# A change to a kernel

A Trainium2 kernel in Tile. Each change is traced through the code before it is run; then its result is given, and at the end why.

## The reference

~~~python
import jax, jax.numpy as jnp
from jax import lax
import numpy as np
D_MODEL = 2048
BATCH = 1
SEQ = 256
DEPTH = 1
MIX_WIDTH = D_MODEL
FOURIER_WIDTH = D_MODEL // 4
FOURIER_GROUPS = 4
FOURIER_GROUP_DIM = FOURIER_WIDTH // FOURIER_GROUPS
RWKV_WIDTH = MIX_WIDTH - FOURIER_WIDTH
RWKV_HEAD_DIM = 64
RWKV_HEADS = RWKV_WIDTH // RWKV_HEAD_DIM
DECAY_LORA = 64
ICLR_LORA = 64
GATE_LORA = 224
D_FF = -(-8 * D_MODEL // (3 * 256)) * 256
ALPHA = (2.0 * DEPTH) ** 0.25
BETA = (8.0 * DEPTH) ** -0.25
LN_EPS = 1e-5
GN_EPS = 64e-5
F_OFF = 0
R_OFF = F_OFF + FOURIER_WIDTH
K_OFF = R_OFF + RWKV_WIDTH
V_OFF = K_OFF + RWKV_WIDTH
G_OFF = V_OFF + RWKV_WIDTH
WF_OFF = G_OFF + GATE_LORA
WB_OFF = WF_OFF + DECAY_LORA
AF_OFF = WB_OFF + DECAY_LORA
AB_OFF = AF_OFF + ICLR_LORA
IN_COLS = AB_OFF + ICLR_LORA
SHIFT_COLS = IN_COLS - R_OFF
kernel_name = "fnet_rwkv7_hybrid_deepnorm_block"
def _layernorm(x, g, b):
    xf = x.astype(jnp.float32)
    mu = jnp.mean(xf, -1, keepdims=True)
    var = jnp.mean(jnp.square(xf - mu), -1, keepdims=True)
    return ((xf - mu) * lax.rsqrt(var + LN_EPS)).astype(x.dtype) * g + b
def _centred_shift(p):
    z = jnp.zeros_like(p[:, :1])
    prev = jnp.concatenate([z, p[:, :-1]], axis=1)
    nxt = jnp.concatenate([p[:, 1:], z], axis=1)
    return 0.5 * (prev + nxt)
def _fourier_mixer(u):
    B, S, _ = u.shape
    ug = u.reshape(B, S, FOURIER_GROUPS, FOURIER_GROUP_DIM).astype(jnp.float32)
    f = jnp.fft.fft2(ug, axes=(1, 3), norm="ortho").real
    return f.reshape(B, S, FOURIER_WIDTH).astype(u.dtype)
def _wkv_scan(r, w, k, v, a, b):
    Bn, H2, N = r.shape[1:]
    def step(state, inp):
        r_t, w_t, k_t, v_t, a_t, b_t = inp
        sa = jnp.einsum('bhij,bhj->bhi', state, a_t)
        state = (state * w_t[:, :, None, :] + sa[..., None] * b_t[:, :, None, :]
                 + v_t[..., None] * k_t[:, :, None, :])
        y_t = jnp.einsum('bhij,bhj->bhi', state, r_t)
        return state, y_t
    s0 = jnp.zeros((Bn, H2, N, N), jnp.float32)
    _, y = lax.scan(step, s0, (r, w, k, v, a, b))
    return y
def _rwkv7_bidir(p, mu_shift, w_up_f, w_up_b, w0_f, w0_b, a_up_f, a_up_b, a0_f, a0_b,
                 g_up, k_k, k_a, r_k, lnx_g, lnx_b):
    B, S, _ = p.shape
    H, N = RWKV_HEADS, RWKV_HEAD_DIM
    p = p + (_centred_shift(p) - p) * mu_shift
    o = lambda off, n: p[..., off - R_OFF: off - R_OFF + n]
    r, k, v = o(R_OFF, RWKV_WIDTH), o(K_OFF, RWKV_WIDTH), o(V_OFF, RWKV_WIDTH)
    g = jax.nn.sigmoid(o(G_OFF, GATE_LORA)) @ g_up
    def decay(wd, up, w0):
        wl = -jax.nn.softplus(-(w0 + jnp.tanh(wd) @ up)) - 0.5
        return jnp.exp(-jnp.exp(wl.astype(jnp.float32)))
    w_f = decay(o(WF_OFF, DECAY_LORA), w_up_f, w0_f)
    w_b = decay(o(WB_OFF, DECAY_LORA), w_up_b, w0_b)
    a_f = jax.nn.sigmoid(a0_f + o(AF_OFF, ICLR_LORA) @ a_up_f)
    a_b = jax.nn.sigmoid(a0_b + o(AB_OFF, ICLR_LORA) @ a_up_b)
    heads = lambda t: t.reshape(B, S, H, N)
    kk = heads(k * k_k).astype(jnp.float32)
    kk = kk / jnp.maximum(jnp.linalg.norm(kk, axis=-1, keepdims=True), 1e-12)
    k_f = k * (1.0 + (a_f - 1.0) * k_a)
    k_b = k * (1.0 + (a_b - 1.0) * k_a)
    flip = lambda t: jnp.flip(t, axis=1)
    f32 = lambda t: heads(t).astype(jnp.float32)
    def both(tf, tb):
        return jnp.swapaxes(jnp.concatenate([tf, flip(tb)], axis=2), 0, 1)
    y = _wkv_scan(both(f32(r), f32(r)), both(f32(w_f), f32(w_b)), both(f32(k_f), f32(k_b)),
                  both(f32(v), f32(v)), both(-kk, -kk),
                  both(kk * f32(a_f), kk * f32(a_b)))
    y = jnp.swapaxes(y, 0, 1)
    y = y[:, :, :H] + flip(y[:, :, H:])
    mu = jnp.mean(y, -1, keepdims=True)
    var = jnp.mean(jnp.square(y - mu), -1, keepdims=True)
    y = ((y - mu) * lax.rsqrt(var + GN_EPS)).reshape(B, S, RWKV_WIDTH).astype(p.dtype)
    y = y * lnx_g + lnx_b
    bonus = jnp.sum(heads(r) * heads(k_f + k_b) * r_k, -1, keepdims=True) * heads(v)
    return (y + bonus.reshape(B, S, RWKV_WIDTH)) * g
def setup_inputs(seed: int = 0) -> dict:
    key = jax.random.key(seed)
    ks = iter(jax.random.split(key, 32))
    L, D, RW = DEPTH, D_MODEL, RWKV_WIDTH
    nrm = lambda shape, scale: jax.random.normal(next(ks), shape, jnp.float32) * scale
    uni = lambda shape, lo, hi: jax.random.uniform(next(ks), shape, jnp.float32, lo, hi)
    x = nrm((BATCH, SEQ, D), 1.0)
    w_in = nrm((L, D, IN_COLS), D ** -0.5)
    w_in = w_in.at[:, :, V_OFF:V_OFF + RW].multiply(BETA)
    return {
        "x": x,
        "w_in": w_in,
        "mu_shift": uni((L, SHIFT_COLS), 0.0, 1.0),
        "w_up_f": nrm((L, DECAY_LORA, RW), 0.1 * DECAY_LORA ** -0.5),
        "w_up_b": nrm((L, DECAY_LORA, RW), 0.1 * DECAY_LORA ** -0.5),
        "w0_f": uni((L, RW), -5.0, 0.0),
        "w0_b": uni((L, RW), -5.0, 0.0),
        "a_up_f": nrm((L, ICLR_LORA, RW), ICLR_LORA ** -0.5),
        "a_up_b": nrm((L, ICLR_LORA, RW), ICLR_LORA ** -0.5),
        "a0_f": nrm((L, RW), 0.1),
        "a0_b": nrm((L, RW), 0.1),
        "g_up": nrm((L, GATE_LORA, RW), GATE_LORA ** -0.5),
        "k_k": 0.85 + nrm((L, RW), 0.02),
        "k_a": 1.0 + nrm((L, RW), 0.02),
        "r_k": nrm((L, RWKV_HEADS, RWKV_HEAD_DIM), 0.1),
        "lnx_g": 1.0 + nrm((L, RW), 0.02),
        "lnx_b": nrm((L, RW), 0.02),
        "w_out": nrm((L, MIX_WIDTH, D), BETA * MIX_WIDTH ** -0.5),
        "ln1_g": 1.0 + nrm((L, D), 0.02),
        "ln1_b": nrm((L, D), 0.02),
        "w_ffn_gate": nrm((L, D, D_FF), BETA * D ** -0.5),
        "w_ffn_up": nrm((L, D, D_FF), BETA * D ** -0.5),
        "w_ffn_down": nrm((L, D_FF, D), BETA * D_FF ** -0.5),
        "ln2_g": 1.0 + nrm((L, D), 0.02),
        "ln2_b": nrm((L, D), 0.02),
    }
def reference(x, w_in, mu_shift, w_up_f, w_up_b, w0_f, w0_b, a_up_f, a_up_b, a0_f, a0_b,
              g_up, k_k, k_a, r_k, lnx_g, lnx_b, w_out, ln1_g, ln1_b,
              w_ffn_gate, w_ffn_up, w_ffn_down, ln2_g, ln2_b):
    for l in range(DEPTH):
        proj = jnp.einsum('bsd,dc->bsc', x, w_in[l])
        y_fourier = _fourier_mixer(proj[..., F_OFF:R_OFF])
        y_rwkv = _rwkv7_bidir(proj[..., R_OFF:], mu_shift[l], w_up_f[l], w_up_b[l],
                              w0_f[l], w0_b[l], a_up_f[l], a_up_b[l], a0_f[l], a0_b[l],
                              g_up[l], k_k[l], k_a[l], r_k[l], lnx_g[l], lnx_b[l])
        mix = jnp.einsum('bsc,cd->bsd', jnp.concatenate([y_fourier, y_rwkv], -1), w_out[l])
        h = _layernorm(ALPHA * x + mix, ln1_g[l], ln1_b[l])
        ff = jax.nn.silu(h @ w_ffn_gate[l]) * (h @ w_ffn_up[l])
        x = _layernorm(ALPHA * h + ff @ w_ffn_down[l], ln2_g[l], ln2_b[l])
    return x
_drawn_inputs = setup_inputs
def setup_inputs(seed=0):
    import zlib
    import numpy as np
    out = dict(_drawn_inputs(seed))
    spreads = {}
    factors = {'w_up_f': 8.0,
     'w_up_b': 8.0,
     'a0_f': 8.0,
     'a0_b': 8.0,
     'k_k': 40.883,
     'k_a': 8.0,
     'lnx_g': 23.048,
     'lnx_b': 24.503,
     'ln1_g': 7.65,
     'ln1_b': 7.864,
     'ln2_g': 8.277,
     'ln2_b': 8.183}
    for name, (base, spread) in spreads.items():
        noise = np.random.default_rng([zlib.crc32(name.encode()), seed]).standard_normal(out[name].shape)
        drawn = base * np.exp(spread * noise) if base else spread * noise
        out[name] = __import__('jax').numpy.asarray(drawn.astype(out[name].dtype))
    for name, factor in factors.items():
        out[name] = (out[name] * factor).astype(out[name].dtype)
    return out
~~~

## The kernel

This version passes the check below. Parts that the changes do not touch are left out, as marked.

~~~python
import heapq
import math
from contextlib import ExitStack, contextmanager
import numpy as np
import concourse.bass as bass
import concourse.tile as tile
from concourse import mybir
F32 = mybir.dt.float32
F32R = mybir.dt.float32r
AF = mybir.ActivationFunctionType
OP = mybir.AluOpType
PSUM = bass.MemoryType.PSUM
D = 2048
S = 256
KD = D // 128
FW = 512
RW = 1536
NPAIR = RW // 128
DFF = 5632
FT = DFF // 128
ALPHA = 2.0 ** 0.25
LN_EPS = 1e-5
GN_EPS = 64e-5
C1 = -0.5 * math.exp(-0.5)
T_W, T_A, T_G0, T_G1 = 0, 1, 2, 3
T_F = 4
T_R = 8
T_K = 20
T_V = 32
NT = 44
V_MU = 0
# ... lines 32 to 35 left out
V_KK = V_A0B + 12
V_KA = V_KK + 12
V_RK = V_KA + 12
V_LG = V_RK + 12
V_LB = V_LG + 12
NV = V_LB + 12
def view(t, off, dims, parts=None):
    base = t if parts is None else t[parts[0]:parts[1]]
    return bass.AP(tensor=base.tensor, offset=base.offset + off, ap=[list(base.ap[0])] + [list(d) for d in dims])
class Queue:
    def __init__(self, prog, name, engine):
        self.prog, self.name, self.engine = prog, name, engine
    def __getattr__(self, method):
        return lambda *a, **k: self.prog.add(self, method, a, k)
class Program:
    def __init__(self, nc):
        self.nc = nc
        self.ops, self.tiles, self.bias, self.fusing = [], {}, 0, None
        self.act, self.dve, self.pool = Queue(self, "act", nc.scalar), Queue(self, "dve", nc.vector), Queue(self, "pool", nc.gpsimd)
        self.pe, self.sp = Queue(self, "pe", nc.tensor), Queue(self, "sp", nc.sync)
    @contextmanager
    def ahead(self, n):
        self.bias, old = n, self.bias
        yield
        self.bias = old
    @contextmanager
    def fused(self):
        self.fusing = len(self.ops)
        yield
        self.fusing = None
    @contextmanager
    def together(self):
        n = len(self.ops)
        yield
        group = [k for k in range(n, len(self.ops)) if self.ops[k]["q"] is self.pe]
        preds = sorted({p for k in group for p in self.ops[k]["preds"] if p < n})
        for k in group:
            self.ops[k]["preds"] = preds + [p for p in self.ops[k]["preds"] if p >= n]
    @staticmethod
    def region(ap):
        dims, t = [list(d) for d in ap.ap], ap.tensor
        if bass.MemoryType.PSUM in str(t._space):
# ... lines 78 to 101 left out
    @staticmethod
    def count(ap):
        n = 1
        for _, k in list(ap.ap)[1:]:
            n *= k
        return n
    def cost(self, eng, method, outs, ins, k, args):
        n = max(self.count(x) for x in outs + ins)
        psum = any(bass.MemoryType.PSUM in str(x.tensor._space) for x in outs + ins if hasattr(x.tensor, "_space"))
        ptrs = sum(1 for x in ins if self.count(x) == 1) if n > 1 else 0
        if eng == "pe":
            n, m = self.count(outs[0]), self.count(ins[0])
            if ins[0].dtype == F32R:
                return max(107, n / 2.4 + 3)
            if method == "transpose":
                return 109 if m == 128 and ins[0].ap[0][1] == 128 else 56
            return max(m, n) * 4 / 2.4 * (1.0 if max(m, n) > 64 else 0.76) + 3 if m != 32 else 30
        if eng == "act":
            return 54 + 0.833 * n + 93 * ptrs + (40 if not psum else 0)
        if eng == "pool":
            return (40 if method == "memset" else 147) + (0.9 if method == "memset" else 2.15) * n + 150 * ptrs
        if eng == "sp":
            return max(500, 4 * self.count(outs[0]) * list(outs[0].ap)[0][1] / 360)
        if method == "reciprocal":
            return 65 + 6.5 * n
        half = method in ("tensor_copy", "tensor_scalar") and not psum
        return 69 + (0.52 if half else 1.04) * n + 60 * ptrs
    @staticmethod
    def mode(out, a):
        return a.ap[0][1], 128 if a.ap[0][1] == 128 and out.ap[0][1] > 64 else out.ap[0][1]
    def add(self, queue, method, args, kw):
        aps = [x for x in list(args) + list(kw.values()) if hasattr(x, "tensor") and hasattr(x, "ap")]
        outs = [kw["out"]] if "out" in kw else aps[:1]
        ins = [x for x in aps if x is not outs[0]]
# ... lines 136 to 169 left out
    LAT = ((143, 131, 159, 270, 124), (128, 127, 155, 256, 120), (75, 74, 102, 250, 67), (197, 200, 200, 0, 190),
           (1900, 1900, 1900, 2000, 1900))
    TICK = 10240 / 3
    TILING, TABLE = 11000.0, 3000.0
    def clock(self, t, c, rows):
        left, now = c, t
        while left > 1e-9:
            k = int(now // self.TICK)
            rate = 1.0 if self.columns.get(k - 1, 0) >= 3060 else 0.5
            d = min(left / rate, (k + 1) * self.TICK - now + 1e-6)
            self.columns[k] = self.columns.get(k, 0) + d * rate * 2.4 * rows
            left -= d * rate
            now += d
        return now - t
# ... lines 184 to 260 left out
class Ring:
    def __init__(self, pool, name, shape, n, dt=F32):
        self.tiles, self.at = [pool.tile(shape, dt, name=f"{name}{j}", tag=f"{name}{j}", bufs=1) for j in range(n)], 0
    def next(self):
        self.at += 1
        return self.tiles[(self.at - 1) % len(self.tiles)]
HEAD = ((0, 64), (64, 128))
INCL = (0, [[261, 2], [65, 4], [1, 64]])
EXCL = (1, [[259, 2], [65, 4], [1, 64]])
AHEAD = 1e6
ORDER = (2, 3, 4, 5, 6, 0, 1, 7)
FOURIER = 0
APART = 2
TRIES = [(w, h) for w in (10, 20, 35, 50, 70, 100, 150) for h in (0, 250, 500, 1000, 1500, 2000, 3000)]
def body(ctx, tc, i, out):
    nc = tc.nc
    pr = Program(nc)
    act, dve, pool, pe, sp = pr.act, pr.dve, pr.pool, pr.pe, pr.sp
    ctx.enter_context(tc.manual_schedule())
    consts = ctx.enter_context(tc.tile_pool(name="consts", bufs=1))
    psum = ctx.enter_context(tc.tile_pool(name="psum", bufs=1, space=PSUM))
    dram = ctx.enter_context(tc.tile_pool(name="dram", bufs=1, space=bass.MemoryType.DRAM))
# ... lines 283 to 286 left out
    mm, sc, ch = (Ring(psum, n, [128, 512], k) for n, k in (("mm", 2), ("sc", 2), ("ch", 3)))
# ... lines 288 to 291 left out
    ybank = Ring(psum, "yb", [128, 512], 1)
    def weights(src, spare=[]):
        raw = raws.next()
        sp.dma_start(out=raw, in_=src)
        parts = []
        for j in range(2):
            hi, lo = spare.pop() if spare else (his.next(), los.next())
            half = raw[:, j * 512:(j + 1) * 512]
            act.copy(hi, half)
            dve.tensor_tensor(lo, half, hi.bitcast(F32), op=OP.subtract)
            parts.append((hi, lo))
        return parts
    def products(acc, parts, k0, src):
        for k in range(4 * len(parts)):
            (hi, lo), ks = parts[k // 4], slice(k % 4 * 128, k % 4 * 128 + 128)
            pe.matmul(acc, hi[:, ks], src[:, k0 + k, :], start=k0 + k == 0, stop=False)
            pe.matmul(acc[:, S:2 * S], lo[:, ks], src[:, k0 + k, 0:S], start=False, stop=k0 + k == 15)
    def const(name, shape):
        t = consts.tile(shape, F32, name=name)
        sp.dma_start(out=t, in_=i[name])
        return t
    def col(base, j):
        return vec[:, base + j:base + j + 1]
    ws = Ring(consts, "w", [128, 2, 2, 4, 128], 3)
    mx = mixer.enter_context(tc.tile_pool(name="mx", bufs=1))
    xT = consts.tile([128, KD, 2 * S], F32R, name="xT")
    first = [mm.next(), mm.next()]
    with pr.ahead(AHEAD):
        for q in range(4):
            for j in range(2):
                n, k = 2 * q + j, slice(4 * q + 2 * j, 4 * q + 2 * j + 2)
                raw = raws.next()
                sp.dma_start(out=raw[:, 0:512], in_=i["xT"][q][:, j * 512:(j + 1) * 512])
                sp.dma_start(out=raw[:, 512:1024], in_=i["w_in"][(T_W, T_A)[j], q // 2][:, q % 2 * 512:(q % 2 + 1) * 512])
                v, w = raw[:, 0:512].rearrange("p (k s) -> p k s", s=S), raw[:, 512:1024]
                hi, lo = xT[:, k, 0:S], xT[:, k, S:2 * S]
                act.copy(hi, v)
                dve.tensor_tensor(lo, v, hi.bitcast(F32), op=OP.subtract)
                if j == 0:
                    parts = []
                wh, wl = his.next(), los.next()
                act.copy(wh, w)
                dve.tensor_tensor(wl, w, wh.bitcast(F32), op=OP.subtract)
                parts.append((wh, wl))
            for acc, part in zip(first, parts):
                products(acc, [part], 4 * q, xT)
    vec = const("vec", [128, NV])
    hmu = consts.tile([128, 44], F32, name="hmu")
    omm = consts.tile([128, 44], F32, name="omm")
    dve.tensor_scalar(hmu, vec[:, V_MU:V_MU + 44], 0.5, None, op0=OP.mult)
    dve.tensor_scalar(omm, vec[:, V_MU:V_MU + 44], -1.0, 1.0, op0=OP.mult, op1=OP.add)
    hw0 = consts.tile([128, 48], F32, name="hw0")
    dve.tensor_scalar(hw0, vec[:, V_W0F:V_W0F + 48], 0.5, None, op0=OP.mult)
    hka = consts.tile([128, 12], F32, name="hka")
    omka = consts.tile([128, 12], F32, name="omka")
    dve.tensor_scalar(hka, vec[:, V_KA:V_KA + 12], 0.5, None, op0=OP.mult)
    dve.tensor_scalar(omka, vec[:, V_KA:V_KA + 12], -0.5, 1.0, op0=OP.mult, op1=OP.add)
    eps = consts.tile([128, 2], F32, name="eps")
    dve.memset(eps[:, 0:1], LN_EPS)
    dve.memset(eps[:, 1:2], GN_EPS)
    def project(wsrc, tl, src):
        if first:
            return first.pop(0)
        acc = mm.next()
        for h in range(2):
            products(acc, weights(wsrc[tl, h]), 8 * h, src)
        return acc
    def ring(name, shape, n, dt=F32):
        return Ring(mx, name, shape, n, dt)
    pps = ring("pp", [128, S + 2], 2)
    pss = ring("ps", [128, S], 1)
    for t in pps.tiles:
        pool.memset(t[:, 0:S + 2:S + 1], 0.0)
    def evac(acc, dst):
        act.copy(dst, acc[:, S:2 * S])
        dve.tensor_tensor(dst, acc[:, 0:S], dst, op=OP.add)
    def shifted(tl, dst):
        acc = project(i["w_in"], tl, xT)
        p, s = pps.next(), pss.next()
        evac(acc, p[:, 1:S + 1])
        dve.tensor_tensor(s, p[:, 0:S], p[:, 2:S + 2], op=OP.add)
        act.activation(dst, p[:, 1:S + 1], AF.Copy, scale=omm[:, tl:tl + 1])
        dve.scalar_tensor_tensor(dst, s, hmu[:, tl:tl + 1], dst, op0=OP.mult, op1=OP.add)
    lora = mx.tile([128, 2, S], F32, name="lora")
    low = mx.tile([128, 2, 2, S], F32R, name="low")
    for j, tl in enumerate((T_W, T_A)):
        t = lora[:, j, :]
        shifted(tl, t)
        if tl == T_W:
            act.activation(t, t, AF.Tanh)
        for d in range(2):
            (a0, a1), (b0, b1) = HEAD[d], HEAD[1 - d]
            act.copy(low[a0:a1, d, j, :], t[a0:a1])
            dve.tensor_tensor(low[b0:b1, d, j, :], t[a0:a1], low[a0:a1, d, j, :].bitcast(F32), op=OP.subtract)
    for j, tl in enumerate((T_G0, T_G1)):
        t = lora[:, j, :]
        shifted(tl, t)
        act.activation(t, t, AF.Tanh, scale=0.5)
        dve.tensor_scalar(t, t, 0.5, 0.5, op0=OP.mult, op1=OP.add)
    ident = const("ident", [128, 128])
    ones2 = const("ones2", [128, 128])
# ... lines 393 to 395 left out
    R = {n[0]: ring(*n) for n in (
        ("up", [128, 4, 128], 1), ("uh", [128, 4, 128], 1, F32R), ("ul", [128, 4, 128], 1, F32R),
        ("upg", [128, 2, 128], 1), ("k", [128, S], 1), ("th", [128, 2, S], 1), ("ta", [128, 2, S], 1),
        ("e", [128, 2, 4, 65], 1), ("f", [128, 2, 4, 65], 1), ("dec", [128, 4, 2], 3),
        ("kx", [128, S], 1), ("sq", [128, S], 1), ("kk", [128, S], 1), ("r", [128, S], 1),
        ("bs", [128, S], 2), ("xb", [128, 2, 4, 3, 64], 1), ("ar", [128, 2, 4, 3, 64], 3), ("bg", [128, 2 * S], 1),
        ("bk", [128, 2, 8, 64], 3), ("v", [128, S], 3), ("sv", [128, 4, 2, 2, 64], 2), ("wt", [128, 256], 1),
        ("wx", [128, 256], 1), ("to", [128, 256], 1),
        ("mt", [128, 32, 32], 1), ("tt", [128, 8, 32], 1), ("tmp", [128, 128], 1),
        ("ti", [128, 8, 128], 2), ("t1", [128, 4, 32], 1), ("v1s", [128, 4, 32], 1), ("gs", [128, 128], 1),
        ("sd", [128, 2, 64], 1), ("bst", [128, 4, 6], 1), ("mv", [128, 4, 2], 1), ("rs", [128, 4], 1),
        ("yn", [128, 4, 64], 1), ("ym", [128, S], 1), ("mr", [128, S], 1))}
    mix = [dram.tile([128, S], F32, name=f"mix{k}") for k in range(KD)]
    md = [dram.tile([128, 256], F32, name=f"md{j}") for j in range(2)]
    for t in R["ar"].tiles:
        pool.memset(t[64:128, :, :, 1, :], 0.0)
        pool.memset(t[0:64, :, :, 2, :], 0.0)
    for t in R["ti"].tiles:
        pool.memset(t, 0.0)
    for d, (b0, b1) in enumerate(HEAD[::-1]):
        pool.memset(R["ul"].tiles[0][b0:b1, 2 * d:2 * d + 2, :].bitcast(F32), 0.0)
    def both(t):
        return t.rearrange("p (c t) -> p c t", t=64)[:, None].to_broadcast([128, 2, 4, 64])
    def split(t):
        return t.rearrange("p d (c t) -> p d c t", t=64)
    def prepare(p):
# ... lines 422 to 427 left out
        for d, (a0, a1) in enumerate(HEAD):
# ... lines 429 to 437 left out
        e, f, dec = R["e"].next(), R["f"].next(), R["dec"].next()
        ef, ff = e.rearrange("p d c t -> p d (c t)"), f.rearrange("p d c t -> p d (c t)")
        for j in range(2):
            pool.memset(view(e, 260 * j + 64 * (1 - j), [[65, 4]]), 0.0)
        dve.tensor_scalar(view(e, *INCL), split(th), C1, C1, op0=OP.mult, op1=OP.add)
        dve.tensor_tensor_scan(ff[:, 0, ::-1], rmask, ef[:, 0, ::-1], 0.0, op0=OP.mult, op1=OP.add)
        dve.tensor_tensor_scan(ff[:, 1, :], rmask, ef[:, 1, :], 0.0, op0=OP.mult, op1=OP.add)
        act.activation(e, f, AF.Exp)
        act.activation(f, f, AF.Exp, scale=-1.0)
        pool.tensor_copy(dec[:, :, 0], e[:, 0, :, 0])
        pool.tensor_copy(dec[:, :, 1], e[:, 1, ::-1, 64])
        kd, kx, sq, kk = (R[n].next() for n in ("th", "kx", "sq", "kk"))
        dve.tensor_scalar(kd, ta, hka[:, p:p + 1], omka[:, p:p + 1], op0=OP.mult, op1=OP.add)
        pool.tensor_tensor(kd, kd, k[:, None, :].to_broadcast([128, 2, S]), op=OP.mult)
        act.activation(kx, k, AF.Copy, scale=col(V_KK, p))
        act.activation(sq, kx, AF.Square)
        n2 = sc.next()
        pe.matmul(n2[:, 0:S], ones2, sq, start=True, stop=True)
        act.activation(sq, n2[:, 0:S], AF.Sqrt)
        dve.tensor_scalar(sq, sq, 1e-12, None, op0=OP.max)
        dve.reciprocal(sq, sq)
        dve.tensor_tensor(kk, kx, sq, op=OP.mult)
        dve.scalar_tensor_tensor(sq, kx, -0.5, sq, op0=OP.mult, op1=OP.mult)
        ar, xb = R["ar"].next(), R["xb"].next()
        dve.tensor_tensor(ar[:, :, :, 0, :], both(kk), view(f, *INCL), op=OP.mult)
        dve.scalar_tensor_tensor(ta, ta, 1.0, sq[:, None, :].to_broadcast([128, 2, S]), op0=OP.add, op1=OP.mult)
        dve.tensor_tensor(xb[:, :, :, 0, :], split(ta), view(e, *EXCL), op=OP.mult)
        pool.tensor_tensor(xb[:, :, :, 1, :], split(kd), view(e, *EXCL), op=OP.mult)
        act.copy(xb[64:128, :, :, 2, :], xb[64:128, :, :, 0, :])
        r, bs = R["r"].next(), R["bs"].next()
        shifted(T_R + p, r)
        for h, (a0, a1) in enumerate(HEAD):
            rb = r[a0:a1].rearrange("p (c t) -> p c t", t=64)[:, None].to_broadcast([64, 2, 4, 64])
            dve.tensor_tensor(ar[a0:a1, :, :, 1 + h, :], rb, view(f, *EXCL, parts=(a0, a1)), op=OP.mult)
        pool.tensor_tensor(bs, kd[:, 0, :], kd[:, 1, :], op=OP.add)
        dve.scalar_tensor_tensor(bs, bs, col(V_RK, p), r, op0=OP.mult, op1=OP.mult)
        w = ws.next()
        for d in (1, 0):
            for h, (a0, a1) in enumerate(HEAD):
                s = sc.next()
                for c in range(4):
                    xv = xb[a0:a1, d, c, h:h + 2, :].rearrange("p a b -> p (a b)")
                    av = ar[a0:a1, d, c, 0:2 + h:1 + h, :]
                    pe.matmul(s[:, c * 128:(c + 1) * 128], xv, av, start=True, stop=True)
                dve.tensor_tensor(w[:, d, h, :, :], s.rearrange("p (c t) -> p c t", t=128),
                                  smask[:, d:d + 1, :].to_broadcast([128, 4, 128]), op=OP.mult)
        return dict(dec=dec, ar=ar, bs=bs, w=w, xb=xb)
    def tokens(st):
        bk, xb = R["bk"].next(), st["xb"]
        for h, (a0, a1) in enumerate(HEAD):
            tp = sc.next()
            for d in range(2):
                for c in range(4):
                    q = d * 4 + c
                    xv = xb[a0:a1, d, c, h:h + 2, :].rearrange("p a b -> p (a b)")
                    pe.transpose(tp[:, q * 64:(q + 1) * 64], xv, ident[a0:a1, a0:a1])
            act.copy(bk[:, h, :, :].rearrange("p q c -> p (q c)"), tp)
        st["bk"] = bk
    def values(p, st):
        v, sv = R["v"].next(), R["sv"].next()
        shifted(T_V + p, v)
        vp = ch.next()
        for m in range(2):
            pe.transpose(vp[:, m * 128:(m + 1) * 128], v[:, m * 128:(m + 1) * 128], ident)
        for h in range(2):
            a0, a1 = HEAD[h]
            b0, b1 = HEAD[1 - h]
            for j in range(2):
                src = vp[64 * j:64 * j + 64, 0:S].rearrange("p (m h i) -> p m h i", h=2, i=64)[:, :, h, None, :]
                act.copy(sv[b0:b1, j:4:2, :, h, :], src.to_broadcast([64, 2, 2, 64]))
            pool.memset(view(sv, h * 64, [[3 * 256 + 128, 2], [1, 64]], parts=(a0, a1)), 0.0)
        st.update(v=v, sv=sv)
# ... lines 510 to 532 left out
        def solved(d, a):
            return view(to, 16 * d, [[4, 4], [32, 8], [1, 4]], parts=(a, a + 32))
        def blocks(t):
            return t.rearrange("p c (m g) -> p c m g", g=4)
# ... lines 537 to 559 left out
        for h, (a0, a1) in enumerate(HEAD):
            act.copy(w[a0:a1, :, h, :, 0:64], ar[a0:a1, :, :, 0, :])
        st["ti"] = ti
    def recur(p, st):
        w, ar, bk, sv, ti, dec = (st[n] for n in ("w", "ar", "bk", "sv", "ti", "dec"))
        y = ybank.next()
        for c in range(4):
# ... lines 567 to 569 left out
            for d in range(2):
                for h, (a0, a1) in enumerate(HEAD):
                    pe.matmul(g[a0:a1, d * 64:d * 64 + 64], w[:, d, h, cd[d], 0:64], sv[:, cd[d], d, h, :], start=True, stop=True)
            act.copy(gs, g[:, 0:128])
            if not first:
                for h in range(2):
                    for d in range(2):
                        o0, cb = 64 * (cd[d] % 2), (cd[d] // 2) * 128 + h * 64
                        pe.matmul(y[o0:o0 + 64, cb:cb + 64], ar[:, d, cd[d], 1 + h, :], sv[:, cd[d], d, h, :],
                                  start=False, stop=False)
            if c in (1, 2):
                sd = R["sd"].next()
                for h, (a0, a1) in enumerate(HEAD):
                    for d in range(2):
                        act.activation(sd[a0:a1, d, :], sv[a0:a1, cd[d], d, h, :], AF.Copy, scale=dec[a0:a1, c + 1, d:d + 1])
            u = nar.next()
            for d in range(2):
                pe.matmul(u[:, d * 64:d * 64 + 64], ti[:, d * 4 + cd[d], :], gs[:, d * 64:d * 64 + 64], start=True, stop=True)
            for h, (a0, a1) in enumerate(HEAD):
                dst = view(sv, cd[0] * 256 + h * 64, [[(cd[1] - cd[0]) * 256 + 128, 2], [1, 64]], parts=(a0, a1))
                (act.copy if h == 0 else dve.tensor_copy)(dst, u[a0:a1, 0:128].rearrange("p (d i) -> p d i", i=64))
            if c < 3:
                s = nar.next()
                for d in range(2):
                    for h, (a0, a1) in enumerate(HEAD):
                        pe.matmul(s[a0:a1, d * 64:d * 64 + 64], bk[:, h, d * 4 + cd[d], :], sv[:, cd[d], d, h, :],
                                  start=True, stop=True)
                for d in range(2):
                    for h, (a0, a1) in enumerate(HEAD):
                        dst, ps, dc = sv[a0:a1, cd[d] + 1 - 2 * d, d, h, :], s[a0:a1, d * 64:d * 64 + 64], dec[a0:a1, c + 1, d:d + 1]
                        if first:
                            dve.tensor_scalar(dst, ps, dc, None, op0=OP.mult)
                        else:
                            dve.scalar_tensor_tensor(dst, ps, dc, sd[a0:a1, d, :], op0=OP.mult, op1=OP.add)
            for h in range(2):
                for d in range(2):
                    o0, cb = 64 * (cd[d] % 2), (cd[d] // 2) * 128 + h * 64
                    pe.matmul(y[o0:o0 + 64, cb:cb + 64], w[:, d, h, cd[d], 64:128], sv[:, cd[d], d, h, :],
                              start=first and h == 0, stop=c == 3 and h == 1)
        bp, gp, bg, up = ch.next(), ch.next(), R["bg"].next(), R["upg"].next()
        sp.dma_start(out=up, in_=i["lora_up"][p, :, 4:6])
        pe.matmul(bp, ones2, st["bs"], start=True, stop=True)
        with pr.fused():
            for j in range(2):
                pe.matmul(gp, up[:, j, :], lora[:, j, :], start=j == 0, stop=j == 1)
        act.copy(bg[:, 0:S], bp)
        act.copy(bg[:, S:2 * S], gp)
        bst, mv, rs, yn, ym = (R[n].next() for n in ("bst", "mv", "rs", "yn", "ym"))
        yv = y[:, 0:256].rearrange("p (s n) -> p s n", n=64)
        for j in range(4):
            dve.bn_stats(bst[:, j, :], yv[:, j, :])
        for j in range(4):
            dve.bn_aggr(mv[:, j, :], bst[:, j, :])
        act.activation(rs, mv[:, :, 1], AF.Sqrt, bias=eps[:, 1:2])
        dve.reciprocal(rs, rs)
        for j in range(4):
            dve.tensor_scalar(yn[:, j, :], yv[:, j, :], mv[:, j, 0:1], rs[:, j:j + 1], op0=OP.subtract, op1=OP.mult)
        yt = ch.next()
        for j in range(2):
            pe.transpose(yt[:, j * 128:(j + 1) * 128], yn[:, 2 * j:2 * j + 2, :].rearrange("p a b -> p (a b)"), ident)
        act.activation(ym, yt[:, 0:S], AF.Identity, scale=col(V_LG, p), bias=col(V_LB, p))
        v = st["v"]
        pool.tensor_tensor(bg[:, 0:S], bg[:, 0:S], v, op=OP.mult)
        pool.tensor_tensor(ym, ym, bg[:, 0:S], op=OP.add)
        pool.tensor_tensor(ym, ym, bg[:, S:2 * S], op=OP.mult)
        sp.dma_start(out=mix[4 + p], in_=ym)
    fin = [dram.tile([128, S], F32, name=f"fin{g}") for g in range(4)]
    def fourier_in():
        for g in range(4):
            acc, u = project(i["w_in"], T_F + g, xT), R["mr"].next()
            evac(acc, u)
            sp.dma_start(out=fin[g], in_=u)
    def fourier():
        ctab = R["f"].next().rearrange("p d c t -> p (d c t)")[:, 0:516].rearrange("p (a b s) -> p a b s", a=2, b=2)
        dtab = R["k"].next()[:, 0:130]
        ta = R["ta"].next().rearrange("p a b -> p (a b)")
        uc, even = ta[:, 0:260], ta[0:65, 260:389]
        sp.dma_start(out=ctab, in_=i["dft_s"])
        sp.dma_start(out=dtab, in_=i["dft_d"])
        low_half = [R[n].next() for n in ("kx", "sq", "kk", "r")]
        high_half = R["xb"].next().rearrange("p a b c d -> p (a b c d)")
        th, e = R["th"].next(), R["e"].next().rearrange("p d c t -> p (d c t)")
        us = [th[:, j, :] for j in range(2)] + [e[:, j * S:(j + 1) * S] for j in range(2)]
        for g, u in enumerate(us):
            sp.dma_start(out=u, in_=fin[g])
            a, f = sc.next(), sc.next()
            for t in range(2):
                pe.matmul(a[:, t * 130:(t + 1) * 130], u[:, t * 128:(t + 1) * 128], dtab, start=True, stop=True)
            act.copy(uc, a[:, 0:260])
            for n in range(2):
                for t in range(2):
                    pe.matmul(f[0:65, n * S:n * S + 129], uc[:, t * 130 + n * 65:t * 130 + n * 65 + 65], ctab[:, n, t, :],
                              start=t == 0, stop=t == 1)
            act.copy(even, f[0:65, 0:129])
            odd, ms = f[0:65, S:S + 129], (low_half[g][0:65], high_half[0:65, g * S:(g + 1) * S])
            for m, ops in zip(ms, ((OP.add, OP.subtract), (OP.subtract, OP.add))):
                dve.tensor_tensor(m[:, 0:129], even, odd, op=ops[0])
                dve.tensor_tensor(m[:, 255:128:-1], even[:, 1:128], odd[:, 1:128], op=ops[1])
            sp.dma_start(out=mix[g][0:65], in_=ms[0])
            sp.dma_start(out=mix[g][65:128], in_=ms[1][1:64])
# ... lines 670 to 679 left out
    for t in range(2):
        sp.dma_start(out=zs[t], in_=i["x"][t * 128:(t + 1) * 128, :])
    def tokens_out(wsrc, lhs, banks, extra, order, spare, finish, midway=lambda: None):
        size, last, keep = len(order) // 4, order[-1][0], (len(spare) + len(his.tiles)) // 2
        left = {(q, t): size for q in range(4) for t in range(2)}
        begun = set()
        for n, ks in enumerate([[s] for s in order[:-keep]] + [order[-keep:]]):
# ... lines 687 to 717 left out
    loads = [R[n].tiles[0][:, j, :] for n in ("ta", "th") for j in range(2)]
    for n, k in enumerate(2 * kp + j for kp in ORDER for j in range(2)):
        m = loads[n % 4]
        sp.dma_start(out=m, in_=mix[k])
        act.copy(xT[:, k, 0:S], m)
        dve.tensor_tensor(xT[:, k, S:2 * S], m, xT[:, k, 0:S].bitcast(F32), op=OP.subtract)
    lst, lmv, lrs = ([consts.tile([128] + s, F32, name=f"{n}{t}") for t in range(2)]
                     for n, s in (("lst", [5, 6]), ("lmv", [2]), ("lrs", [3])))
    banks = [mm.tiles, chain[0:2], [chain[2], ybank.tiles[0]], sc.tiles]
    def moments(t, n):
        mv, rs = lmv[t], lrs[t]
        dve.bn_aggr(mv, lst[t][:, 0:n, :])
        act.activation(rs[:, 0:1], mv[:, 1:2], AF.Sqrt, bias=eps[:, 0:1])
        dve.tensor_scalar(rs[:, 1:2], mv[:, 0:1], -1.0, None, op0=OP.mult)
        dve.reciprocal(rs[:, 0:1], rs[:, 0:1])
        dve.tensor_tensor(rs[:, 2:3], rs[:, 0:1], rs[:, 1:2], op=OP.mult)
    def normalise(z, t, g, b, way):
        mean, rs = lmv[t][:, 0:1], lrs[t]
        if way == "dve":
            dve.scalar_tensor_tensor(z, z, mean, g, op0=OP.subtract, op1=OP.mult)
            dve.scalar_tensor_tensor(z, z, rs[:, 0:1], b, op0=OP.mult, op1=OP.add)
        elif way == "shared":
            act.activation(z, z, AF.Identity, bias=rs[:, 1:2])
            dve.scalar_tensor_tensor(z, z, rs[:, 0:1], g, op0=OP.mult, op1=OP.mult)
            pool.tensor_tensor(z, z, b, op=OP.add)
        else:
            act.activation(z, z, AF.Identity, scale=rs[:, 0:1], bias=rs[:, 2:3])
            pool.tensor_tensor(z, z, g, op=OP.mult)
            pool.tensor_tensor(z, z, b, op=OP.add)
    def row(name, cs):
        return i[name][None, cs].to_broadcast([128, cs.stop - cs.start])
    g1, b1 = ws.tiles[2].rearrange("p a b c d -> p (a b c d)"), [t.rearrange("p a b c -> p (a b c)") for t in R["bk"].tiles[0:2]]
# ... lines 750 to 763 left out
    def rows():
        sp.dma_start(out=g1, in_=row("ln1_g", slice(0, D)))
        for h in range(2):
            sp.dma_start(out=b1[h], in_=row("ln1_b", slice(h * 1024, (h + 1) * 1024)))
# ... lines 768 to 773 left out
    ahead = []
    def apart(acc, parts, t):
        two = lambda a: a.rearrange("p (n s) -> p n s", s=S)[:, :, t * 128:(t + 1) * 128]
        for k in range(8):
            (hi, lo), ks = parts[k // 4], slice(k % 4 * 128, k % 4 * 128 + 128)
            pe.matmul(two(acc), hi[:, ks], two(xT[:, k, :]), start=k == t == 0, stop=False)
            pe.matmul(two(acc)[:, 1], lo[:, ks], two(xT[:, k, :])[:, 0], start=False, stop=False)
# ... lines 781 to 791 left out
    ffn = ctx.enter_context(tc.tile_pool(name="ffn", bufs=1))
    fes = [Ring(ffn, f"fe{j}", [128, S], 2) for j in range(2)]
    h1 = ffn.tile([128, FT, 2, S], F32R, name="h1")
    gt = ffn.tile([128, 2, 1024], F32, name="gt")
# ... lines 796 to 798 left out
    for f in range(FT):
        for h in range(2) if f >= 2 else ():
            for j in range(2):
                products(accs[f][j], ahead.pop(0) if ahead else weights(i["w_gu"][2 * f + j, h]), 8 * h, xT)
        parts = []
        for j, acc in enumerate(accs[f]):
            e = fes[j].next()
            evac(acc, e)
            parts.append(e)
        act.activation(parts[0], parts[0], AF.Silu)
        pool.tensor_tensor(parts[0], parts[0], parts[1], op=OP.mult)
        act.copy(h1[:, f, 0, :], parts[0])
        pool.tensor_tensor(h1[:, f, 1, :], parts[0], h1[:, f, 0, :].bitcast(F32), op=OP.subtract)
    act.activation(lrs[0][:, 0:1], parts[0][:, 0:1], AF.Sqrt, scale=0.0, bias=eps[:, 0:1])
    order = [(q, k) for q in range(4) for k in range(FT // 2)]
    spare = [(xT[:, k, :], xT[:, k + 1, :]) for k in range(0, KD, 2)]
    def second_norm(t):
        for j in range(4):
            cs = slice(j * 512, (j + 1) * 512)
            normalise(zs[t][:, cs], t, g2[:, cs], b2[:, cs], ("dve", "shared")[j % 2])
            sp.dma_start(out=out[t * 128:(t + 1) * 128, cs], in_=zs[t][:, cs])
    tokens_out(i["w_down"], lambda k: (h1[:, k, 0, :], h1[:, k, 1, :]), banks, mm.tiles[0], order, spare, second_norm)
    pr.flush(TRIES)
def _constants():
    p = np.arange(128)
# ... lines 824 to 882 left out
def kernel(**inputs):
    import concourse.bacc as bacc
    from concourse.bass_utils import run_bass_kernel_spmd
    host = _layout(inputs)
    nc = bacc.Bacc("TRN2", target_bir_lowering=False, num_devices=1)
    ins = {n: nc.dram_tensor(f"in_{n}_dram", v.shape, F32, kind="ExternalInput").ap() for n, v in host.items()}
    out = nc.dram_tensor("out_0_dram", (S, D), F32, kind="ExternalOutput").ap()
    with tile.TileContext(nc) as tc, ExitStack() as ctx:
        body(ctx, tc, ins, out)
    r = run_bass_kernel_spmd(nc, [{f"in_{n}_dram": v for n, v in host.items()}], core_ids=[0])
    return r.results[0]["out_0_dram"].reshape(1, S, D)
~~~

## The check

Each version is built for the chip and then run in the instruction-level simulator with its race detector on. The run must end, and the outputs must be finite and agree with the reference within bounds. A version can fail by a data race, a semaphore race, a deadlock, NaN or inf, wrong values, a read of memory that it has not written, or a refusal by the build. The simulator fills memory that was never written with NaN and refuses most reads of bytes that still belong to an earlier tile. Tile gives a tile its slot at its first write; tiles of one tag take their slots in the order in which the code first writes them, while other ready work may be reordered; a deadlock over slots is found when the kernel is built.

## Change 1, to the kernel above

~~~diff
--- before.py
+++ after.py
@@ -109,16 +109,20 @@
         n = max(self.count(x) for x in outs + ins)
         psum = any(bass.MemoryType.PSUM in str(x.tensor._space) for x in outs + ins if hasattr(x.tensor, "_space"))
         ptrs = sum(1 for x in ins if self.count(x) == 1) if n > 1 else 0
+        kw_op = k.get("op")
         if eng == "pe":
             n, m = self.count(outs[0]), self.count(ins[0])
             if ins[0].dtype == F32R:
-                return max(107, n / 2.4 + 3)
+                return max(107, n * 0.455)
             if method == "transpose":
-                return 109 if m == 128 and ins[0].ap[0][1] == 128 else 56
-            return max(m, n) * 4 / 2.4 * (1.0 if max(m, n) > 64 else 0.76) + 3 if m != 32 else 30
+                return 109 if m == 128 and ins[0].ap[0][1] == 128 else 56 if ins[0].ap[0][1] == 128 else 30
+            side = 0.5 if ins[0].ap[0][1] == 64 or m == 64 else 1.0
+            return max(m, n) * 4 / 2.4 * side + 3 if m != 32 else 30
         if eng == "act":
             return 54 + 0.833 * n + 93 * ptrs + (40 if not psum else 0)
         if eng == "pool":
+            if kw_op == OP.pow:
+                return 500
             return (40 if method == "memset" else 147) + (0.9 if method == "memset" else 2.15) * n + 150 * ptrs
         if eng == "sp":
             return max(500, 4 * self.count(outs[0]) * list(outs[0].ap)[0][1] / 360)
@@ -306,6 +310,11 @@
             (hi, lo), ks = parts[k // 4], slice(k % 4 * 128, k % 4 * 128 + 128)
             pe.matmul(acc, hi[:, ks], src[:, k0 + k, :], start=k0 + k == 0, stop=False)
             pe.matmul(acc[:, S:2 * S], lo[:, ks], src[:, k0 + k, 0:S], start=False, stop=k0 + k == 15)
+    def summed(acc, parts, k0, src):
+        for k in range(4 * len(parts)):
+            (hi, lo), ks = parts[k // 4], slice(k % 4 * 128, k % 4 * 128 + 128)
+            for w, c in ((hi, 0), (hi, S), (lo, 0)):
+                pe.matmul(acc, w[:, ks], src[:, k0 + k, c:c + S], start=k0 + k == c == 0 and w is hi, stop=k0 + k == 15 and w is lo)
     def const(name, shape):
         t = consts.tile(shape, F32, name=name)
         sp.dma_start(out=t, in_=i[name])
@@ -315,7 +324,7 @@
     ws = Ring(consts, "w", [128, 2, 2, 4, 128], 3)
     mx = mixer.enter_context(tc.tile_pool(name="mx", bufs=1))
     xT = consts.tile([128, KD, 2 * S], F32R, name="xT")
-    first = [mm.next(), mm.next()]
+    first = [mm.next()[:, 0:S], mm.next()[:, 0:S]]
     with pr.ahead(AHEAD):
         for q in range(4):
             for j in range(2):
@@ -334,7 +343,7 @@
                 dve.tensor_tensor(wl, w, wh.bitcast(F32), op=OP.subtract)
                 parts.append((wh, wl))
             for acc, part in zip(first, parts):
-                products(acc, [part], 4 * q, xT)
+                summed(acc, [part], 4 * q, xT)
     vec = const("vec", [128, NV])
     hmu = consts.tile([128, 44], F32, name="hmu")
     omm = consts.tile([128, 44], F32, name="omm")
@@ -346,15 +355,14 @@
     omka = consts.tile([128, 12], F32, name="omka")
     dve.tensor_scalar(hka, vec[:, V_KA:V_KA + 12], 0.5, None, op0=OP.mult)
     dve.tensor_scalar(omka, vec[:, V_KA:V_KA + 12], -0.5, 1.0, op0=OP.mult, op1=OP.add)
-    eps = consts.tile([128, 2], F32, name="eps")
-    dve.memset(eps[:, 0:1], LN_EPS)
-    dve.memset(eps[:, 1:2], GN_EPS)
+    mhalf = consts.tile([128, 4], F32, name="mhalf")
+    dve.memset(mhalf, -0.5)
     def project(wsrc, tl, src):
         if first:
             return first.pop(0)
-        acc = mm.next()
+        acc = mm.next()[:, 0:S]
         for h in range(2):
-            products(acc, weights(wsrc[tl, h]), 8 * h, src)
+            summed(acc, weights(wsrc[tl, h]), 8 * h, src)
         return acc
     def ring(name, shape, n, dt=F32):
         return Ring(mx, name, shape, n, dt)
@@ -368,10 +376,9 @@
     def shifted(tl, dst):
         acc = project(i["w_in"], tl, xT)
         p, s = pps.next(), pss.next()
-        evac(acc, p[:, 1:S + 1])
+        act.activation(p[:, 1:S + 1], acc, AF.Copy, scale=hmu[:, tl:tl + 1])
         dve.tensor_tensor(s, p[:, 0:S], p[:, 2:S + 2], op=OP.add)
-        act.activation(dst, p[:, 1:S + 1], AF.Copy, scale=omm[:, tl:tl + 1])
-        dve.scalar_tensor_tensor(dst, s, hmu[:, tl:tl + 1], dst, op0=OP.mult, op1=OP.add)
+        dve.scalar_tensor_tensor(dst, acc, omm[:, tl:tl + 1], s, op0=OP.mult, op1=OP.add)
     lora = mx.tile([128, 2, S], F32, name="lora")
     low = mx.tile([128, 2, 2, S], F32R, name="low")
     for j, tl in enumerate((T_W, T_A)):
@@ -403,7 +410,7 @@
         ("wx", [128, 256], 1), ("to", [128, 256], 1),
         ("mt", [128, 32, 32], 1), ("tt", [128, 8, 32], 1), ("tmp", [128, 128], 1),
         ("ti", [128, 8, 128], 2), ("t1", [128, 4, 32], 1), ("v1s", [128, 4, 32], 1), ("gs", [128, 128], 1),
-        ("sd", [128, 2, 64], 1), ("bst", [128, 4, 6], 1), ("mv", [128, 4, 2], 1), ("rs", [128, 4], 1),
+        ("bst", [128, 4, 6], 1), ("mv", [128, 4, 2], 1), ("rs", [128, 4], 1), ("nt", [128, 4], 1),
         ("yn", [128, 4, 64], 1), ("ym", [128, S], 1), ("mr", [128, S], 1))}
     mix = [dram.tile([128, S], F32, name=f"mix{k}") for k in range(KD)]
     md = [dram.tile([128, 256], F32, name=f"md{j}") for j in range(2)]
@@ -451,13 +458,16 @@
         pool.tensor_tensor(kd, kd, k[:, None, :].to_broadcast([128, 2, S]), op=OP.mult)
         act.activation(kx, k, AF.Copy, scale=col(V_KK, p))
         act.activation(sq, kx, AF.Square)
-        n2 = sc.next()
-        pe.matmul(n2[:, 0:S], ones2, sq, start=True, stop=True)
-        act.activation(sq, n2[:, 0:S], AF.Sqrt)
-        dve.tensor_scalar(sq, sq, 1e-12, None, op0=OP.max)
-        dve.reciprocal(sq, sq)
-        dve.tensor_tensor(kk, kx, sq, op=OP.mult)
-        dve.scalar_tensor_tensor(sq, kx, -0.5, sq, op0=OP.mult, op1=OP.mult)
+        n2, nt, nb = sc.next(), R["nt"].next(), sc.next()
+        for m in range(2):
+            pe.matmul(n2[:, 2 * m:2 * m + 2], sq[:, m * 128:(m + 1) * 128], ones2[:, 0:128:64], start=True, stop=True)
+        dve.tensor_scalar(nt, n2[:, 0:4], 1e-24, None, op0=OP.max)
+        pool.tensor_tensor(nt, nt, mhalf, op=OP.pow)
+        act.copy(sq.rearrange("p (m i) -> p m i", i=64), nt[:, :, None].to_broadcast([128, 4, 64]))
+        for m in range(2):
+            pe.transpose(nb[:, m * 128:(m + 1) * 128], sq[:, m * 128:(m + 1) * 128], ident)
+        dve.tensor_tensor(kk, kx, nb[:, 0:S], op=OP.mult)
+        act.activation(sq, kk, AF.Copy, scale=-0.5)
         ar, xb = R["ar"].next(), R["xb"].next()
         dve.tensor_tensor(ar[:, :, :, 0, :], both(kk), view(f, *INCL), op=OP.mult)
         dve.scalar_tensor_tensor(ta, ta, 1.0, sq[:, None, :].to_broadcast([128, 2, S]), op0=OP.add, op1=OP.mult)
@@ -473,24 +483,24 @@
         dve.scalar_tensor_tensor(bs, bs, col(V_RK, p), r, op0=OP.mult, op1=OP.mult)
         w = ws.next()
         for d in (1, 0):
-            for h, (a0, a1) in enumerate(HEAD):
-                s = sc.next()
-                for c in range(4):
+            pair = [sc.next(), sc.next()]
+            for c in range(4):
+                for h, (a0, a1) in enumerate(HEAD):
                     xv = xb[a0:a1, d, c, h:h + 2, :].rearrange("p a b -> p (a b)")
                     av = ar[a0:a1, d, c, 0:2 + h:1 + h, :]
-                    pe.matmul(s[:, c * 128:(c + 1) * 128], xv, av, start=True, stop=True)
+                    pe.matmul(pair[h][:, c * 128:(c + 1) * 128], xv, av, start=True, stop=True)
+            for h, s in enumerate(pair):
                 dve.tensor_tensor(w[:, d, h, :, :], s.rearrange("p (c t) -> p c t", t=128),
                                   smask[:, d:d + 1, :].to_broadcast([128, 4, 128]), op=OP.mult)
         return dict(dec=dec, ar=ar, bs=bs, w=w, xb=xb)
     def tokens(st):
         bk, xb = R["bk"].next(), st["xb"]
-        for h, (a0, a1) in enumerate(HEAD):
-            tp = sc.next()
-            for d in range(2):
-                for c in range(4):
-                    q = d * 4 + c
-                    xv = xb[a0:a1, d, c, h:h + 2, :].rearrange("p a b -> p (a b)")
-                    pe.transpose(tp[:, q * 64:(q + 1) * 64], xv, ident[a0:a1, a0:a1])
+        pair = [sc.next(), sc.next()]
+        for q in range(8):
+            for h, (a0, a1) in enumerate(HEAD):
+                xv = xb[a0:a1, q // 4, q % 4, h:h + 2, :].rearrange("p a b -> p (a b)")
+                pe.transpose(pair[h][:, q * 64:(q + 1) * 64], xv, ident[a0:a1, a0:a1])
+        for h, tp in enumerate(pair):
             act.copy(bk[:, h, :, :].rearrange("p q c -> p (q c)"), tp)
         st["bk"] = bk
     def values(p, st):
@@ -577,11 +587,6 @@
                         o0, cb = 64 * (cd[d] % 2), (cd[d] // 2) * 128 + h * 64
                         pe.matmul(y[o0:o0 + 64, cb:cb + 64], ar[:, d, cd[d], 1 + h, :], sv[:, cd[d], d, h, :],
                                   start=False, stop=False)
-            if c in (1, 2):
-                sd = R["sd"].next()
-                for h, (a0, a1) in enumerate(HEAD):
-                    for d in range(2):
-                        act.activation(sd[a0:a1, d, :], sv[a0:a1, cd[d], d, h, :], AF.Copy, scale=dec[a0:a1, c + 1, d:d + 1])
             u = nar.next()
             for d in range(2):
                 pe.matmul(u[:, d * 64:d * 64 + 64], ti[:, d * 4 + cd[d], :], gs[:, d * 64:d * 64 + 64], start=True, stop=True)
@@ -591,16 +596,19 @@
             if c < 3:
                 s = nar.next()
                 for d in range(2):
-                    for h, (a0, a1) in enumerate(HEAD):
-                        pe.matmul(s[a0:a1, d * 64:d * 64 + 64], bk[:, h, d * 4 + cd[d], :], sv[:, cd[d], d, h, :],
-                                  start=True, stop=True)
-                for d in range(2):
-                    for h, (a0, a1) in enumerate(HEAD):
-                        dst, ps, dc = sv[a0:a1, cd[d] + 1 - 2 * d, d, h, :], s[a0:a1, d * 64:d * 64 + 64], dec[a0:a1, c + 1, d:d + 1]
-                        if first:
-                            dve.tensor_scalar(dst, ps, dc, None, op0=OP.mult)
-                        else:
-                            dve.scalar_tensor_tensor(dst, ps, dc, sd[a0:a1, d, :], op0=OP.mult, op1=OP.add)
+                    with pr.fused():
+                        for own in (True, False) if c else (False,):
+                            for h, (a0, a1) in enumerate(HEAD):
+                                if own:
+                                    pe.matmul(s[a0:a1, d * 64:d * 64 + 64], ident[a0:a1, a0:a1], sv[a0:a1, cd[d], d, h, :],
+                                              start=True, stop=False)
+                                else:
+                                    pe.matmul(s[a0:a1, d * 64:d * 64 + 64], bk[:, h, d * 4 + cd[d], :], sv[:, cd[d], d, h, :],
+                                              start=first, stop=True)
+                for h, (a0, a1) in enumerate(HEAD):
+                    dst = view(sv, (c + 1) * 256 + h * 64, [[(1 - 2 * c) * 256 + 128, 2], [1, 64]], parts=(a0, a1))
+                    dve.tensor_tensor(dst, s[a0:a1, 0:128].rearrange("p (d i) -> p d i", i=64),
+                                      dec[a0:a1, c + 1, :, None].to_broadcast([64, 2, 64]), op=OP.mult)
             for h in range(2):
                 for d in range(2):
                     o0, cb = 64 * (cd[d] % 2), (cd[d] // 2) * 128 + h * 64
@@ -620,8 +628,8 @@
             dve.bn_stats(bst[:, j, :], yv[:, j, :])
         for j in range(4):
             dve.bn_aggr(mv[:, j, :], bst[:, j, :])
-        act.activation(rs, mv[:, :, 1], AF.Sqrt, bias=eps[:, 1:2])
-        dve.reciprocal(rs, rs)
+        dve.tensor_scalar(rs, mv[:, :, 1], GN_EPS, None, op0=OP.add)
+        pool.tensor_tensor(rs, rs, mhalf, op=OP.pow)
         for j in range(4):
             dve.tensor_scalar(yn[:, j, :], yv[:, j, :], mv[:, j, 0:1], rs[:, j:j + 1], op0=OP.subtract, op1=OP.mult)
         yt = ch.next()
@@ -637,7 +645,7 @@
     def fourier_in():
         for g in range(4):
             acc, u = project(i["w_in"], T_F + g, xT), R["mr"].next()
-            evac(acc, u)
+            act.copy(u, acc)
             sp.dma_start(out=fin[g], in_=u)
     def fourier():
         ctab = R["f"].next().rearrange("p d c t -> p (d c t)")[:, 0:516].rearrange("p (a b s) -> p a b s", a=2, b=2)
@@ -727,9 +735,9 @@
     def moments(t, n):
         mv, rs = lmv[t], lrs[t]
         dve.bn_aggr(mv, lst[t][:, 0:n, :])
-        act.activation(rs[:, 0:1], mv[:, 1:2], AF.Sqrt, bias=eps[:, 0:1])
+        dve.tensor_scalar(rs[:, 0:1], mv[:, 1:2], LN_EPS, None, op0=OP.add)
+        pool.tensor_tensor(rs[:, 0:1], rs[:, 0:1], mhalf[:, 0:1], op=OP.pow)
         dve.tensor_scalar(rs[:, 1:2], mv[:, 0:1], -1.0, None, op0=OP.mult)
-        dve.reciprocal(rs[:, 0:1], rs[:, 0:1])
         dve.tensor_tensor(rs[:, 2:3], rs[:, 0:1], rs[:, 1:2], op=OP.mult)
     def normalise(z, t, g, b, way):
         mean, rs = lmv[t][:, 0:1], lrs[t]
@@ -809,7 +817,6 @@
         pool.tensor_tensor(parts[0], parts[0], parts[1], op=OP.mult)
         act.copy(h1[:, f, 0, :], parts[0])
         pool.tensor_tensor(h1[:, f, 1, :], parts[0], h1[:, f, 0, :].bitcast(F32), op=OP.subtract)
-    act.activation(lrs[0][:, 0:1], parts[0][:, 0:1], AF.Sqrt, scale=0.0, bias=eps[:, 0:1])
     order = [(q, k) for q in range(4) for k in range(FT // 2)]
     spare = [(xT[:, k, :], xT[:, k + 1, :]) for k in range(0, KD, 2)]
     def second_norm(t):
~~~

### Trace

Step 1. The hunks in order.
- `cost`: only time estimates, with `kw_op`.
- `summed`: three 256-column F32R matmuls into one half bank.
- `first`, the preamble and `project` take `[:, 0:S]` of an `mm` bank and call `summed`.
- `eps` goes; `mhalf` [128,4] comes, filled with -0.5.
- `shifted`: `hmu` is applied on ACT, `omm` on DVE straight from PSUM.
- Ring `sd` goes and ring `nt` [128,4] comes.
- `prepare` norm: token-major sums, Pool pow, broadcast and two transposes; two `sc` banks.
- Score matmuls and `tokens`: heads interleaved over a pair of `sc` banks.
- `recur`: the `sd` block is removed; identity matmuls are added into `s`; one DVE multiply per head writes the next state.
- Group norm and `moments`: add eps, then Pool pow.
- `fourier_in`: a plain copy. The closing Sqrt activation is removed.

Step 2. `summed` flags. `start=k0 + k == c == 0 and w is hi` is a chained comparison. At k0+k=0: (hi,0) gives True; (hi,256) False because c is 256; (lo,0) False because w is lo. At k0+k=7 all are False. At 15 only (lo,0) has stop. The sum is hi·hi + hi·lo + lo·hi in columns 0 to 255, the same three products as before. In the preamble, q=1 has k0=4 and no start, so it accumulates. Users of the half bank are `shifted` and `fourier_in`, and both stop reading columns 256 to 511. The FFN keeps `products` with `evac` on its own accumulators. This hunk is consistent.

Step 3. `shifted` algebra. p = 0.5·mu·acc, s = p[t-1] + p[t+1], dst = acc·(1-mu) + s. The edge columns 0 and 257 of `pps` are zeroed by `pool.memset(t[:, 0:S + 2:S + 1], 0.0)`, and a scaled zero is still zero. Could ACT and DVE read the `mm` bank together? The DVE read needs s, which needs p from ACT, so they are ordered. There is one PSUM tensor input, which the Trainium skill's PSUM page permits on VectorE.

Step 4. Norm. `n2[:, 2m:2m+2]` is sq-block transposed times columns 0 and 64 of `ones2`, so row = token and column = head. Both starts clear bank bits, but neither group accumulates later. `nt` is max(·, 1e-24) to the power -0.5, which equals 1/max(norm, 1e-12). `sq.rearrange("p (m i) -> p m i", i=64)` has 4 groups: group 2m+h receives `nt[:, 2m+h]`. Transposing 128-column block m gives row h·64+i and column token, matching `kx`. `nb` is in the other `sc` bank. `mhalf` is memset before any reader. Pool operands `nt` and `mhalf` are both SBUF, and no Pool access touches PSUM. sq = -0.5·kk equals the former value. The Trainium skill does not say whether Pool accepts pow; no printed line refuses it.

Step 5. Interleaved heads. Head 0 uses rows 0-63 and `pair[0]`; head 1 uses rows 64-127 and `pair[1]`. Different row tiles thus write different banks. For q=0, 3 and 7, `xb[a0:a1, q // 4, q % 4, ...]` selects (0,0), (0,3), (1,3), the old pairs (d,c). Each bank is read only after its eight transposes or four matmuls. Nothing is lost.

Step 6. `recur` destination indices. The seeds in `values` are at chunk 0 for d=0 and chunk 3 for d=1, so cd = (c, 3-c). The new `view(sv, (c + 1) * 256 + h * 64, [[(1 - 2 * c) * 256 + 128, 2], [1, 64]])` gives, at d=0, chunk c+1. At d=1 it gives chunk c+1+1-2c = 2-c. For c=0 these are 1 and 2; for c=1, 2 and 1; for c=2, 3 and 0. They equal `cd[d] + 1 - 2 * d`. The decay broadcast `dec[a0:a1, c + 1, :, None]` has shape [64,2,64], as intended.

Step 7. Accumulation bits in `s`. For c=1, d=0: identity h=0 starts on partitions 0-63, identity h=1 on 64-127, then both `bk` matmuls accumulate with `start=first`. `first` is assigned in the left-out lines; its use with zero seeds indicates c==0. Does the start of d=1 wipe d=0? Group d=0 is already finished by then, and `pr.fused()` is there to keep each d together. Identity matmuls of the two row tiles write different quadrants, where the PSUM page measures collisions only per bank × quadrant. The bits hold.

Step 8. What does the identity matmul read? It reads `sv[a0:a1, cd[d], d, h, :]`, in place of the removed `sd`, which copied this region times the decay. The removed block stood before `u = nar.next()`. The new read stands after the line pair
`dst = view(sv, cd[0] * 256 + h * 64, [[(cd[1] - cd[0]) * 256 + 128, 2], [1, 64]], parts=(a0, a1))` and `(act.copy if h == 0 else dve.tensor_copy)(dst, u[...])`.
For c=1, cd=(1,2): h=0 writes partitions 0-63 at offset 256, which is [chunk 1, d 0, h 0], and at 256+384=640=2·256+128, which is [chunk 2, d 1, h 0]. The identity matmul reads exactly those: sv[0:64, 1, 0, 0] and sv[0:64, 2, 1, 0]. For h=1 both add 64 on partitions 64-127.

Step 9. Is the old state held in those partitions, or elsewhere? `values` puts v in `sv[b0:b1, ...]` and zeroes the seed state in `parts=(a0, a1)`. The next state also goes to `a0:a1`. So state and u share one place: g and the `ar` matmul into y consume the state, then u replaces it. `bk` confirms it: for h=0, `xb` slots 0 and 1 become rows 0-63 (paired with u) and 64-127 (paired with v).

Step 10. Consequence. The old update was dec·(S + bkᵀ[u;v]). The new one is dec·(u + bkᵀ[u;v]) for c=1 and c=2. u is indexed by token and S by key channel, so the two do not coincide. At c=0 S is zero and no own term is issued, so that step is right. From c=1 on, the carried state is dropped and u enters in its place. The matmul follows the copies in code order and reads what they wrote, so keeping that dependence delivers u on every schedule. Steps c=2 and c=3 of each direction get a wrong y for all twelve pairs. With w0 near -5 the per-token decay is about 0.996, so the lost state matters.

Step 11. Finite? u, bk and dec stay bounded; the wrong state is a sum of finite terms, later group-normalised. Nothing drives it to inf.

Step 12. Remaining places. Group norm adds GN_EPS and takes pow -0.5 over [128,4], and `moments` does the same over one column; both replace Sqrt and reciprocal. Printed lines no longer name `eps` or `sd`; hidden uses cannot be judged. `nt` adds 32 bytes per partition while `sd` frees 512.

Step 13. Ranking. The overwritten state read of steps 8 to 10 is certain on every schedule. Pow on Pool and a hidden `eps` use are only possibilities. The forecast is a finished run with finite but wrong outputs.

Verdict before the run: it gives wrong values (chance of passing: 4 in 100).

### Result

The version gave wrong values.

~~~text
output 0 (1, 256, 2048): relative error 5.058e-01 (under 2e-2 is asked for); farthest at (0, 128, 1878): 4.9209136962890625 for -28.458457946777344
~~~

## Trying a fix

Steps 8 to 10 found this fault. The message's 5.058e-01, with 4.92 for -28.46 at token 128, fits `u` entering the carried state. The identity product must read `sv` before the copies of `u`; one start over both directions keeps the second from clearing the first's bits.

~~~diff
--- before.py
+++ after.py
@@ -591,19 +591,18 @@
             for d in range(2):
                 pe.matmul(u[:, d * 64:d * 64 + 64], ti[:, d * 4 + cd[d], :], gs[:, d * 64:d * 64 + 64], start=True, stop=True)
+            if c < 3:
+                s = nar.next()
+                for h, (a0, a1) in enumerate(HEAD) if c else ():
+                    old = view(sv, cd[0] * 256 + h * 64, [[(cd[1] - cd[0]) * 256 + 128, 2], [1, 64]], parts=(a0, a1))
+                    pe.matmul(s[a0:a1, 0:128], ident[a0:a1, a0:a1], old, start=True, stop=False)
             for h, (a0, a1) in enumerate(HEAD):
                 dst = view(sv, cd[0] * 256 + h * 64, [[(cd[1] - cd[0]) * 256 + 128, 2], [1, 64]], parts=(a0, a1))
                 (act.copy if h == 0 else dve.tensor_copy)(dst, u[a0:a1, 0:128].rearrange("p (d i) -> p d i", i=64))
             if c < 3:
-                s = nar.next()
                 for d in range(2):
                     with pr.fused():
-                        for own in (True, False) if c else (False,):
-                            for h, (a0, a1) in enumerate(HEAD):
-                                if own:
-                                    pe.matmul(s[a0:a1, d * 64:d * 64 + 64], ident[a0:a1, a0:a1], sv[a0:a1, cd[d], d, h, :],
-                                              start=True, stop=False)
-                                else:
-                                    pe.matmul(s[a0:a1, d * 64:d * 64 + 64], bk[:, h, d * 4 + cd[d], :], sv[:, cd[d], d, h, :],
-                                              start=first, stop=True)
+                        for h, (a0, a1) in enumerate(HEAD):
+                            pe.matmul(s[a0:a1, d * 64:d * 64 + 64], bk[:, h, d * 4 + cd[d], :], sv[:, cd[d], d, h, :],
+                                      start=first, stop=True)
                 for h, (a0, a1) in enumerate(HEAD):
                     dst = view(sv, (c + 1) * 256 + h * 64, [[(1 - 2 * c) * 256 + 128, 2], [1, 64]], parts=(a0, a1))
~~~

The identity product now reads the carried state, and the copies of `u` must wait for that read. One 128-column start per head leaves both directions' bits set until the `bk` products add. The risk is the unprinted `nar`: `u` and `s` are now live together, so a ring of one tile would lose `u`. With three `ch` banks that is unlikely; two tiles suffice, and no memory is added. Chance of passing: 86 in 100.

The patched version stopped with an error in the simulator.

~~~text
RuntimeError: I-1709: start=False matmul into ch1_89 outside an open accumulation group in that PSUM bank (none started, already stopped, or the data belongs to another group): missing start=True?
~~~

### A second try, on top of the first

The wrong-value fault cannot be judged yet, because the first patch fell short and the run stopped earlier. The message names a `start=False` matmul into `ch1_89`, likely the bank of `s`, with no open group; the cause lies in the flags of that patch. For c=1 and 2 each head opens one group over columns 0 to 127. The `bk` product of d=0 then adds to columns 0 to 63 with `stop=True`, which closes that group in the head's quadrants. The product of d=1, still `start=first` and so False, comes after the stop. Only d=1 may stop there, while at c=0 each product is its own group and keeps both flags. As the two directions write disjoint columns, one `fused` block over all four products should also hold their order.

~~~diff
--- before.py
+++ after.py
@@ -600,9 +600,9 @@
                 (act.copy if h == 0 else dve.tensor_copy)(dst, u[a0:a1, 0:128].rearrange("p (d i) -> p d i", i=64))
             if c < 3:
-                for d in range(2):
-                    with pr.fused():
+                with pr.fused():
+                    for d in range(2):
                         for h, (a0, a1) in enumerate(HEAD):
                             pe.matmul(s[a0:a1, d * 64:d * 64 + 64], bk[:, h, d * 4 + cd[d], :], sv[:, cd[d], d, h, :],
-                                      start=first, stop=True)
+                                      start=first, stop=first or d == 1)
                 for h, (a0, a1) in enumerate(HEAD):
                     dst = view(sv, (c + 1) * 256 + h * 64, [[(1 - 2 * c) * 256 + 128, 2], [1, 64]], parts=(a0, a1))
~~~

Each head's group now runs from its identity product through d=0 and stops at d=1; at c=0 four single groups remain. `products` likewise opens a wide group and closes it on a part of its columns. The remaining risks are unprinted: whether `fused` keeps four products in order, and whether `nar` gives `u` and `s` different tiles. A value fault elsewhere could still show, but the other hunks recount correctly. Chance of passing: 87 in 100.

The patched version passed the check.

The pass confirms that the identity products before the copies, with one group over both directions and its stop at d=1, give values within bounds; the patched version was not run on a chip. The patch cures the fault and keeps the change. It gives up some freedom of order: the copies of `u` wait for those reads, and one `fused` block spans both directions. The tries guessed at `nar`, the bank of `s` and `fused`, from left-out lines.

## Why change 1 failed

The rule is the code's own order of write before read: a matmul that stands after a copy into the same bytes of `sv` receives what the copy wrote. Before the change the `sd` block protected the state, since it took its scaled copy ahead of `u = nar.next()`. A chip honouring the order of the change would compute the same wrong state; not run.

The first try broke a second rule, with flags that it set itself. In this kernel the simulator lets a `start=False` matmul add only inside an open accumulation group, and a stop closes the group in its quadrants even when the product covers a part of its columns. So the stop belongs on the last product of a group. The Trainium skill's PSUM page reports no observable effect of `last_mm` on hardware: the bits stay set until the next `first_mm` there. The early stop is therefore a fault against the group rule, and by that page not one of the sums.

The trace in hindsight. The forecast was right. Step 8 decided it, with steps 9 and 10 giving the storage and the arithmetic. Step 7 closes on measured collisions per bank × quadrant, but the PSUM page also quotes AWS's guide that different row tiles cannot access one PSUM bank at the same time. The patched version keeps identity matmuls of two row tiles into one bank, so that chip question stays open. Step 7 also guessed `first` from left-out lines, and step 4 took the contents of `ones2` and `ident` from the left-out `_constants`. The patched version keeps Pool pow, the transposed norm, `summed`, the paired heads, the identity matmuls and the removal of `sd` and the printed `eps`, so the check accepts them together; this says nothing about pow on a chip.

To carry over. When a saved copy of a buffer is replaced by a later direct read of that buffer, check whether any write to the same bytes stands between the old read's place and the new one; here the solved u overwrites the state in place. When one start is widened over several products, move the stop to the last of them.
